# A change to a kernel

A Trainium2 kernel in raw Bass. Each change is traced through the code before it is run; then its result is given, and at the end why.

## The inputs

From the reference program:

~~~python
D_MODEL = 1024
BATCH = 1
SEQ = 128
DEPTH = 1
DEC_BATCH = 1
DEC_SEQ = 512
PAST_LEN = 128
GRID_W = 64
RMS_EPS = 1e-6
S5_WIDTH = D_MODEL // 2
S5_GROUP = 16
S5_GROUPS = S5_WIDTH // S5_GROUP
S5_STATE = 64
HG_HEADS = 4
HG_DK = 128
HG_DV = (D_MODEL // 2) // HG_HEADS
HG_WIDTH = HG_HEADS * HG_DV
HG_KW = HG_HEADS * HG_DK
HG_CHUNK = 64
N_EXPERTS = 16
N_GROUPS = 4
EXPERTS_PER_GROUP = N_EXPERTS // N_GROUPS
TOP_K = 2
D_FF = D_MODEL
MOE_BLOCK = 128
IN_COLS = S5_WIDTH + 3 * HG_KW + 2 * HG_WIDTH + 2 * D_MODEL
IN_SPLITS = (S5_WIDTH, S5_WIDTH + HG_KW, S5_WIDTH + 2 * HG_KW, S5_WIDTH + 3 * HG_KW,
             S5_WIDTH + 3 * HG_KW + HG_WIDTH, S5_WIDTH + 3 * HG_KW + 2 * HG_WIDTH,
             S5_WIDTH + 3 * HG_KW + 2 * HG_WIDTH + D_MODEL)
kernel_name = 'hybrid_s5_hgrn2_moe_diffusion_step'
~~~

The reference program's inputs, by name, type and shape:

~~~text
x_prompt: float32 [1, 128, 1024]
x_sample: float32 [1, 512, 1024]
state_s5_re: float32 [1, 1, 2, 32, 64]
state_s5_im: float32 [1, 1, 2, 32, 64]
state_hg: float32 [1, 1, 2, 4, 128, 128]
c: float32 [1, 1024]
c_ctx: float32 [1024]
w_ada: float32 [1, 1024, 6144]
b_ada: float32 [1, 6144]
norm1_w: float32 [1, 1024]
norm2_w: float32 [1, 1024]
w_in: float32 [1, 1024, 5120]
s5_lam_re: float32 [1, 2, 32, 64]
s5_lam_im: float32 [1, 2, 32, 64]
s5_log_step: float32 [1, 2, 32]
s5_b_re: float32 [1, 32, 64, 16]
s5_b_im: float32 [1, 32, 64, 16]
s5_c_re: float32 [1, 32, 16, 64]
s5_c_im: float32 [1, 32, 16, 64]
s5_d: float32 [1, 32, 16]
s5_w_glu: float32 [1, 512, 512]
s5_b_glu: float32 [1, 512]
hg_lb_logits: float32 [1, 2, 512]
hg_norm_w: float32 [1, 512]
w_br_s5: float32 [1, 512, 1024]
w_br_hg: float32 [1, 512, 1024]
w_out: float32 [1, 1024, 1024]
router_w: float32 [1024, 16]
router_b: float32 [16]
moe_w_gate: float32 [1, 16, 1024, 1024]
moe_w_up: float32 [1, 16, 1024, 1024]
moe_w_down: float32 [1, 16, 1024, 1024]
norm_f_w: float32 [1024]
~~~

## The kernel

This version passes the check below. Parts that the changes do not touch are left out, as marked.

~~~python
import numpy as np
import concourse.bass as bass
from concourse import mybir
from contextlib import ExitStack
F32 = mybir.dt.float32
I32 = mybir.dt.int32
U8 = mybir.dt.uint8
ALU = mybir.AluOpType
ACT = mybir.ActivationFunctionType
AX = mybir.AxisListType
P = 128
D = 1024
KD = D // P
SAMPLE = 512
PROMPT = 128
TOK = SAMPLE + PROMPT
HALF = TOK // 2
CH = TOK // P
SCH = SAMPLE // P
EPS = 1e-6
BLK = 8
NB = TOK // BLK
SB = SAMPLE // BLK
PB = PROMPT // BLK
GROUPS, STATE, GC = 32, 64, 16
PAIRS = GROUPS // 2
SLOT = 2 * 2 * PAIRS
KW = (2 * BLK - 1) * GC
TWO_PI = 6.283185307179586
MAGIC = 12582912.0
HEADS = 4
LEVELS = 7
TINY = 2.0 ** -60
EXPERTS, EGROUPS, EPG = 16, 4, 4
MB = 64
OVER = (2 * TOK - EXPERTS) // MB
NBLK = EXPERTS + OVER
X_ROWS = (NBLK + 1) * MB
Y_ROWS = NBLK * MB
DFF = 1024
KF = DFF // P
T_ADA1, T_U, T_Q, T_FF, T_FB, T_V, T_ADA2, T_GLU, T_ADA3, T_G, T_MERGE = 0, 16, 20, 24, 28, 32, 36, 54, 56, 70, 74
TILES = T_MERGE + 3 * KD
RING = 6
ADA_MID = T_GLU - T_ADA2
K_STEP = 10
SMALL = {}
# ... lines 48 to 54 left out
SMALL_COLS = _at
CONST = {"ident": (0, 128), "ones": (128, 128), "before": (256, 128), "reset_f": (384, 640), "reset_b": (1024, 640),
         "lower": (1664, 16), "eps": (1680, 1)}
CONST_COLS = 1696
def hybrid_step(nc, x_t, x_rows, pos_rows, small, const, masks, stream, w_out, norm_f, hg_state, router_w,
                w_gate, w_up, w_down, y_rows, s5_new, hg_new):
    ctx = ExitStack()
    with ctx:
        def sem(name):
            return ctx.enter_context(nc.semaphore(name))
        base = nc.sbuf_base
        base = (base + 63) // 64 * 64
        def at(name, offset, shape, dt=F32):
            return nc.alloc_sbuf_tensor_at(name, shape, dt, offset=base + offset)
        top = [0]
        def put(name, shape, dt=F32):
            size = 4 if dt != U8 else 1
            for n in shape[1:]:
                size *= n
            here = top[0]
            top[0] = (here + size + 63) // 64 * 64
            return at(name, here, shape, dt)
# ... lines 77 to 79 left out
        mod = put("mod", [P, 48, 2])
        csil = put("c_silu", [P, KD, 2])
        scale1 = put("norm_scale1", [P, KD, 2])
        scale2 = put("norm_scale2", [P, KD, 2])
# ... lines 84 to 86 left out
        gone = top[0]
# ... lines 88 to 97 left out
        h_t = put("h_t", [P, KD, TOK])
        ring0 = top[0]
        ring = put("weight_ring", [P, RING, KD, P])
        qs0 = top[0]
# ... lines 102 to 141 left out
        o_sq = at("o_squared", pool0 + 10240, [P, HEADS, P])
        orms = at("o_rms", pool0 + 12288, [P, HEADS, P])
        o_sb = at("o_sb", pool0 + 14336, [P, 2, HEADS, P])
        y_hg = at("y_hg", pool0 + 20480, [P, HEADS, TOK])
        merged = at("merged", qs0, [P, KD, TOK])
        gates = at("gates", qs0 + 20480, [P, 2, 2, 2, HALF])
        mtmp = at("merge_tmp", qs0 + 30720, [P, 2, HALF])
        diag = at("row_diag", qs0 + 33280, [P, 2, 512])
        a2_row = at("scale2_row", pool0, [P, 2, D])
        b2_row = at("shift2_row", pool0 + 8192, [P, 2, D])
        wo = at("w_out_sb", pool0 + 30720, [P, KD, D])
        xp = at("x_and_pos", pool0 + 63488, [P, 2, 2, D])
        x2 = at("x2", small_end, [P, CH, D])
        g2_row = at("gate2_row", ring0, [P, 2, D])
        nf_row = at("norm_f_row", ring0 + 8192, [P, D])
        g1_row = at("gate1_row", ring0 + 12288, [P, 2, D])
        h2 = at("h2", qs0 + 20480, [P, CH, D])
        h2_t = at("h2_t", qs0, [P, KD, TOK])
        zero = at("zero", end, [P, 512])
        assert base + end + 2048 <= nc.sbuf_usable_end
        rt = at("router_tiles", gone, [P, 24, CH * EXPERTS])
        rcmp = at("router_compare", gone + 24 * 320, [P, 2, CH * EXPERTS * EPG])
        rint = at("router_ints", gone + 24 * 320 + 2560, [P, 64], I32)
        rms2 = at("row_rms", gone + 24 * 320 + 2560 + 256, [P, 8 * CH])
        rw = at("router_w_sb", gone + 24 * 320 + 2560 + 448, [P, KD, EXPERTS])
        assert gone + 24 * 320 + 2560 + 448 + 512 <= small_end
        w_slot = [at(f"expert_w{s}", end - (s + 1) * 4096, [P, KD, P]) for s in range(3 * KF)]
        x_blk = at("x_block", qs0, [P, D])
        x_blk_t = at("x_block_t", qs0 + 4096, [P, KD, MB])
        act_t = at("act_t", qs0 + 8192, [P, KF, MB])
        y_blk = at("y_block", qs0 + 12288, [P, 512])
# ... lines 173 to 176 left out
        ps = ctx.enter_context(nc.psum_tensor("ps", [P, 8, 512], F32))
        def pair(job):
            n = job % 3
            return ps[:, 2 * n:2 * n + 2, 0:HALF]
        def pair_flat(job):
            n = job % 3
            return ps[:, 2 * n:2 * n + 2, :]
        def bank(job):
            return ps[:, 6 + job % 2, :]
        u_dram = nc.dram_tensor("u_scratch", [4, P, BLK, NB], F32, kind="Internal").ap()
        g_dram = nc.dram_tensor("g_scratch", [GROUPS, GC, BLK, NB], F32, kind="Internal").ap()
        x_sorted = nc.dram_tensor("x_sorted", [X_ROWS, D], F32, kind="Internal").ap()
        y_sorted = nc.dram_tensor("y_sorted", [Y_ROWS, D], F32, kind="Internal").ap()
# ... lines 190 to 193 left out
        tile_in = [sem(f"tile_in{s}") for s in range(RING)]
        tile_used = sem("tile_used")
        y_hg_ready = sem("y_hg_ready")
        wo_in = sem("wo_in")
# ... lines 198 to 228 left out
        x_blk_in = sem("x_blk_in")
# ... lines 230 to 249 left out
        e_exp = sem("e_exp")
        for_dve = sem("for_dve")
        node_ready = sem("node_ready")
        dve_took = sem("dve_took")
        osq_ready = sem("osq_ready")
        ss2_sum = sem("ss2_sum")
# ... lines 256 to 267 left out
        qd_ready = sem("qd_ready")
        merged_ready = sem("merged_ready")
        row_diag = sem("row_diag")
        sel_ready = sem("sel_ready")
        prod_ready = sem("prod_ready")
        n = 0
        A = {}
        for name, count in (("ss1", 1), ("u", 4), ("q", 4), ("gt", 8), ("x", 8), ("ff", 4), ("fb", 4), ("v", 5),
                            ("y", 4), ("glu", 4), ("kt", 10), ("g", 4), ("oss", 5), ("gate", 16), ("h2t", 5),
                            ("logit", 1)):
            A[name] = n
            n += count
        n = 0
        V = {}
        for name, count in (("ada1", 1), ("k", 4), ("ada2", 1), ("kv", 8), ("diag", 5), ("node", 14 * (CH + 1)), ("o", 5),
                            ("br", 32), ("row", 16), ("wo", 10), ("prefix", 1)):
            V[name] = n
            n += count
        def par(name):
            a, m = SMALL[name]
            return sm[:, a:a + m]
        def con(name):
            a, m = CONST[name]
            return cst[:, a:a + m]
        def bc(ap, axis, m):
            shape = list(ap.shape)
            return ap.unsqueeze(axis).broadcast_to(tuple(shape[:axis] + [m] + shape[axis:]))
        ident, ones = con("ident"), con("ones")
        TOTAL, DEST = NBLK, NBLK + 1
        START = DEST + 2 * CH
        STEPS = [(d, l) for d in range(2) for l in range(LEVELS)]
        ADA_AT = [16 + ADA_MID + (32 - ADA_MID) * s // len(STEPS) for s in range(len(STEPS) + 1)]
        block = ctx.enter_context(nc.Block())
        @block.sync
        def _(sp):
            sp.dma_start(sm[:, :], small).then_inc(small_in, 16)
            for s in range(RING):
                sp.dma_start(ring[:, s, :, :], stream[s, :, :, :]).then_inc(tile_in[s], 16)
                if s == 1:
                    sp.dma_start(x_tt[:, :, :], x_t).then_inc(x_in, 16)
                    sp.dma_start(cst[:, :], const).then_inc(const_in, 16)
            sp.dma_start(mask_f[:, :, :], masks).then_inc(masks_in, 16)
            with sp.Fori(1, TILES // RING) as i:
                for s in range(RING):
                    sp.wait_ge(tile_used, i * RING + (s - RING + 1))
                    sp.dma_start(ring[:, s, :, :], stream[bass.ds(i * RING + s, 1), :, :, :]
                                 .rearrange("a p k c -> p (a k) c")).then_inc(tile_in[s], 16)
            for t in range(TILES // RING * RING, TILES):
                sp.wait_ge(tile_used, t - RING + 1)
                sp.dma_start(ring[:, t % RING, :, :], stream[t, :, :, :]).then_inc(tile_in[t % RING], 16)
            sp.wait_ge(y_hg_ready, CH)
            sp.dma_start(wo[:, :, :], w_out).then_inc(wo_in, 16)
            sp.wait_ge(hg_out, 32)
            for c in range(2):
                sp.dma_start(xp[:, c, 0, :], x_rows[c, :, :]).then_inc(xp_in[c], 16)
                sp.dma_start(xp[:, c, 1, :], pos_rows[c, :, :]).then_inc(xp_in[c], 16)
            sp.wait_ge(tile_used, TILES)
            sp.dma_start(nf_row[:, :], norm_f[0:1, :].partition_broadcast(P)).then_inc(norm_f_in, 16)
            for c in range(2, CH):
# ... lines 327 to 354 left out
        def dest(c, j):
            return rint[:, DEST + CH * j + c:DEST + 1 + CH * j + c]
        def toeplitz(eng, which, loaded):
            for s in which:
                lo = (BLK - 1 - s) * GC
                for r in range(4):
                    eng.dma_start(wt[s * GC:(s + 1) * GC, r, :, :],
                                  kc[r * 32:r * 32 + GC, :, lo:lo + P]).then_inc(loaded, 16)
# ... lines 363 to 365 left out
            def done(ins):
                steps[0] += 1
                ins.then_inc(pool_step, 1)
                pool.wait_ge(pool_step, steps[0])
# ... lines 370 to 439 left out
        def _(act):
# ... lines 441 to 455 left out
            nc.scalar.activation(rms[:, :, :], pair(A["ss1"]), ACT.Sqrt, scale=1.0 / D, bias=eps)\
                .then_inc(act_took, 1)
            def take(job, out, func, src=None, **kw):
                act.wait_ge(for_act, job + 1)
                nc.scalar.activation(out, pair(job) if src is None else src, func, **kw).then_inc(act_took, 1)
            def halves(ap):
                return ap.rearrange("p (a t) -> p a t", a=2)
# ... lines 463 to 513 left out
            def exp_in_place(n):
                act.wait_ge(e_sub, n)
                nc.scalar.activation(ex[:, :, :], ex[:, :, :], ACT.Exp).then_inc(e_exp, 1)
# ... lines 517 to 519 left out
            for n in range(10):
                d, c = divmod(n, CH)
                if n == CH:
                    act.wait_ge(for_dve, V["kv"] + 4)
                job = A["kt"] + n
                take(job, kd_t[:, c, :, :].rearrange("p h d -> p (h d)"), ACT.Copy, pair_flat(job)[:, 0, :])
# ... lines 526 to 529 left out
                nc.scalar.activation(ex[:, :, :], (ff if d == 0 else fb)[:, :, :], ACT.Exp).then_inc(e_exp, 1)
            act.wait_ge(node_ready, len(STEPS))
            for m in range(4):
                take(A["g"] + m, halves(g_hg[:, m, :]), ACT.Silu)
            for c in range(CH):
                act.wait_ge(dve_took, V["o"] + c + 1)
                nc.scalar.activation(o_sq[:, :, :], o_sb[:, c % 2, :, :], ACT.Square).then_inc(osq_ready, 1)
                if c >= 1:
                    act.wait_ge(y_hg_ready, c)
                job = A["oss"] + c
                take(job, orms[:, :, :].rearrange("p h t -> p (h t)"), ACT.Sqrt, pair_flat(job)[:, 0, :],
                     scale=1.0 / P, bias=eps)
            for m in range(KD):
                for w in range(2):
                    if m >= 2:
                        act.wait_ge(dve_took, V["br"] + 4 * (m - 2) + 2 * w + 2)
                    take(A["gate"] + 2 * m + w, gates[:, m % 2, w, :, :], ACT.Sigmoid)
            for c in range(CH):
                act.wait_ge(x2_ready, c + 1)
                nc.scalar.activation(h2[:, c, :], x2[:, c, :], ACT.Square, accum_out=rms2[:, c:c + 1])\
                    .then_inc(ss2_sum, 1)
                act.wait_ge(ss2_sum, c + 1)
                nc.scalar.activation(rms2[:, 8 + c:9 + c], rms2[:, c:c + 1], ACT.Sqrt, scale=1.0 / D, bias=eps)\
                    .then_inc(ss2_ready, 1)
            for c in range(CH):
                job = A["h2t"] + c
                act.wait_ge(for_act, job + 1)
                nc.scalar.activation(h2_t[:, :, c * P:(c + 1) * P].rearrange("p (a k) t -> p a k t", a=2),
                                     pair_flat(job).rearrange("p a (k t) -> p a k t", t=P), ACT.Copy)\
                    .then_inc(act_took, 1)
            take(A["logit"], rt[:, 0, :], ACT.Sigmoid, pair_flat(A["logit"])[:, 0, 0:CH * EXPERTS])
            act.wait_ge(route_ready, 1)
            blocks = act.value_load(rint[0:1, TOTAL:TOTAL + 1], min_val=EXPERTS, max_val=NBLK)
            def copy_x():
                nc.scalar.activation(x_blk_t[:, :, :].rearrange("p k t -> p (k t)"), ps[:, 6, :], ACT.Copy)\
                    .then_inc(xt_copied, 1)
# ... lines 566 to 583 left out
        def _(dve):
            steps = [0]
            vec = nc.vector
            def note(ins):
                steps[0] += 1
                ins.then_inc(dve_step, 1)
            def settle():
                dve.wait_ge(dve_step, steps[0])
            def done(ins):
                note(ins)
                settle()
            def took(ins, job):
                ins.then_inc(dve_took, 1)
                dve.wait_ge(dve_took, job + 1)
            def pos_add():
                xs = x_tt[:, :, 0:SAMPLE].rearrange("p k (r c) -> p k r c", c=64)
                row = bc(par("pos_row").rearrange("p (k r) -> p k r", r=8), 3, 64)
                col = bc(par("pos_col").rearrange("p (k c) -> p k c", c=64), 2, 8)
                for k in range(4):
                    vec.tensor_tensor(xs[:, k, :, :], xs[:, k, :, :], row[:, k, :, :], ALU.add)
                    last = vec.tensor_tensor(xs[:, 4 + k, :, :], xs[:, 4 + k, :, :], col[:, k, :, :], ALU.add)
                last.then_inc(x_ready, 1)
            def norm2(c):
                cv = 0 if c < SCH else 1
                dve.wait_ge(ss2_ready, c + 1)
                done(vec.reciprocal(rms2[:, 8 + c:9 + c], rms2[:, 8 + c:9 + c]))
                done(vec.scalar_tensor_tensor(h2[:, c, :], x2[:, c, :], rms2[:, 8 + c:9 + c], a2_row[:, cv, :],
                                                    ALU.mult, ALU.mult))
                vec.tensor_tensor(h2[:, c, :], h2[:, c, :], b2_row[:, cv, :], ALU.add).then_inc(h2_ready, 1)
            def final(c):
                dve.wait_ge(fss_ready, c + 1)
                if c == 0:
                    dve.wait_ge(norm_f_in, 16)
                done(vec.reciprocal(rms2[:, 24 + c:25 + c], rms2[:, 24 + c:25 + c]))
                vec.scalar_tensor_tensor(fin[c][:, :], fin[c][:, :], rms2[:, 24 + c:25 + c], nf_row[:, :], ALU.mult,
                                               ALU.mult).then_inc(fin_ready, 1)
# ... lines 620 to 631 left out
            for part in (6.28125, 0.0019340515136718750, 1.2556659146e-06):
                done(vec.scalar_tensor_tensor(ang, kk, -part, ang, ALU.mult, ALU.add))
            vec.tensor_scalar(ang, ang, 3.1415925, -3.1415925, ALU.min, ALU.max).then_inc(angle_ready, 1)
            dve.wait_ge(lb_exp, 1)
            done(vec.reciprocal(lb1[:, :], lb[:, :]))
# ... lines 637 to 709 left out
            def vectors(job, j0, count):
                dve.wait_ge(for_dve, job + 1)
                bias = bc(par("b_ada")[:, j0:j0 + count], 2, 2)
                src = bank(job)[:, 0:2 * count].rearrange("p (j v) -> p j v", v=2)
                took(vec.tensor_tensor(mod[:, j0:j0 + count, :], src, bias, ALU.add), job)
# ... lines 715 to 729 left out
            def take_kernels():
                for n in range(4):
                    job = V["k"] + n
                    dve.wait_ge(for_dve, job + 1)
                    src = bank(job).rearrange("p (j d c) -> p j d c", j=2, d=2)
                    cols = kc[:, 4 * (n // 2) + n % 2:4 * (n // 2) + n % 2 + 3:2, :]
                    note(vec.tensor_copy(cols[:, :, 0:P], src[:, :, 1, :]))
                    note(vec.tensor_copy(cols[:, :, P:KW], src[:, :, 0, GC:P]))
                    settle()
                    mid = cols[:, :, P - GC:P]
                    took(vec.tensor_tensor(mid, mid, src[:, :, 0, 0:GC], ALU.add), job)
                vec.tensor_tensor(kc[:, :, P - GC:P], kc[:, :, P - GC:P], dmat[:, :, :], ALU.add).then_inc(kc_ready, 1)
# ... lines 742 to 804 left out
            for m in range(4):
# ... lines 806 to 808 left out
                gate = sig_glu[:, :, :].rearrange("p a n -> p (a n)").rearrange("p (t b) -> p t b", t=BLK)
                vec.tensor_tensor(out, src, gate, ALU.mult).then_inc(glu_used, 1)
            dve.wait_ge(glu_used, 4)
            vec.nop().then_inc(y_s5_ready, 1)
# ... lines 813 to 825 left out
            for n in range(8):
                d, c = divmod(n, 4)
                c = (0, 1, 2, SCH)[c] if d == 0 else (3, 2, 1, SCH)[c]
                job = V["kv"] + n
                dve.wait_ge(for_dve, job + 1)
                src = bank(job).rearrange("p (h v) -> p h v", h=HEADS)
                if c == SCH:
# ... lines 833 to 842 left out
            def take_diag():
                for c in range(CH):
                    job = V["diag"] + c
                    dve.wait_ge(for_dve, job + 1)
                    took(vec.tensor_tensor(att[:, c, :, :], bank(job).rearrange("p (h t) -> p h t", h=HEADS),
                                           bc(ident, 1, HEADS), ALU.mult), job)
            def take_nodes(s):
# ... lines 850 to 853 left out
                def queries(ap):
                    return ap.rearrange("p (h n w c) -> p h n w c", h=HEADS, w=2, c=half)[:, :, :, side, :]
                for c in range(CH):
                    job = V["node"] + s * (CH + 1) + c
                    dve.wait_ge(for_dve, job + 1)
                    of = mask[:, d * LEVELS + l, :].rearrange("p (n w c) -> p n w c", w=2, c=half)[:, :, side, :]
                    vec.copy_predicated(queries(att[:, c, :, :].rearrange("p h t -> p (h t)")), bc(of, 1, HEADS),
                                        queries(bank(job))).then_inc(dve_took, 1)
            def take_vectors(s):
                vectors(V["node"] + s * (CH + 1) + CH, ADA_AT[s], ADA_AT[s + 1] - ADA_AT[s])
            for s, (d, l) in enumerate(STEPS):
                half = (P // 2) >> l
                f_all, k_all = (ff, kf) if d == 0 else (fb, kb)
                def nodes(t):
                    return t[:, :, :].rearrange("p h t -> p (h t)").rearrange("p (n w c) -> p n w c", w=2, c=half)
                b, e, x, kv, qv = nodes(f_all), nodes(ex), nodes(node_x[s % 2]), nodes(k_all), nodes(q)
                n = HEADS * TOK // (2 * half)
# ... lines 871 to 891 left out
            take_vectors(len(STEPS) - 1)
            dve.wait_ge(dve_took, V["node"] + (CH + 1) * len(STEPS))
            note(vec.scalar_tensor_tensor(scale2[:, :, :], mod[:, 32:40, :], 1.0, bc(par("norm2"), 2, 2), ALU.add,
                                          ALU.mult))
            vec.nop().then_inc(att_ready, 1)
# ... lines 897 to 903 left out
            def finish(c):
                dve.wait_ge(act_took, A["oss"] + c + 1)
                done(vec.reciprocal(orms[:, :, :], orms[:, :, :]))
                done(vec.tensor_tensor(o_sb[:, c % 2, :, :], o_sb[:, c % 2, :, :], orms[:, :, :], ALU.mult))
                for h in range(HEADS):
                    last = vec.scalar_tensor_tensor(y_hg[:, h, c * P:(c + 1) * P], o_sb[:, c % 2, h, :],
                                                    par("hg_norm")[:, h:h + 1], g_hg[:, h, c * P:(c + 1) * P],
                                                    ALU.mult, ALU.mult)
                last.then_inc(y_hg_ready, 1)
                dve.wait_ge(y_hg_ready, c + 1)
            for c in range(CH):
                job = V["o"] + c
                dve.wait_ge(for_dve, job + 1)
                took(vec.tensor_copy(o_sb[:, c % 2, :, :], bank(job).rearrange("p (h t) -> p h t", h=HEADS)), job)
                if c >= 1:
                    finish(c - 1)
            finish(CH - 1)
            for m in range(KD):
                for w in range(2):
                    dve.wait_ge(act_took, A["gate"] + 2 * m + w + 1)
                    for a in range(2):
                        job = V["br"] + 4 * m + 2 * w + a
                        dve.wait_ge(for_dve, job + 1)
                        out = mtmp[:, a, :] if w == 0 else merged[:, m, a * HALF:(a + 1) * HALF]
                        took(vec.tensor_tensor(out, bank(job)[:, 0:HALF], gates[:, m % 2, w, a, :], ALU.mult), job)
                vec.tensor_tensor(merged[:, m, :], merged[:, m, :], mtmp[:, :, :].rearrange("p a t -> p (a t)"),
                                  ALU.add).then_inc(merged_ready, 1)
                dve.wait_ge(merged_ready, m + 1)
            ROWS = ((g1_row, mod[:, 16:24, :]), (a2_row, scale2[:, :, :]), (b2_row, mod[:, 24:32, :]),
                    (g2_row, mod[:, 40:48, :]))
            def make_diag(n):
                src = ROWS[n // 4][1][:, 4 * (n % 2):4 * (n % 2) + 4, n // 2 % 2]
                vec.tensor_tensor(diag[:, n % 2, :].rearrange("p (k t) -> p k t", k=4), bc(ident, 1, 4), bc(src, 2, P),
                                  ALU.mult).then_inc(row_diag, 1)
            dve.wait_ge(tile_used, TILES)
            make_diag(0)
            for n in range(16):
                if n + 1 < 16:
                    make_diag(n + 1)
                job = V["row"] + n
                dve.wait_ge(for_dve, job + 1)
                took(vec.tensor_copy(ROWS[n // 4][0][:, n // 2 % 2, 512 * (n % 2):512 * (n % 2) + 512], bank(job)),
                     job)
            for c in range(CH):
                cv = 0 if c < SCH else 1
                dve.wait_ge(xp_in[c % 2], 32 * (c // 2) + (32 if c < SCH else 16))
                if c < SCH:
                    done(vec.tensor_tensor(xp[:, c % 2, 0, :], xp[:, c % 2, 0, :], xp[:, c % 2, 1, :], ALU.add))
                for half in range(2):
                    job = V["wo"] + 2 * c + half
                    cols = slice(512 * half, 512 * half + 512)
                    dve.wait_ge(for_dve, job + 1)
                    took(vec.tensor_tensor(x2[:, c, cols], bank(job), g1_row[:, cv, cols], ALU.mult), job)
                vec.tensor_tensor(x2[:, c, :], x2[:, c, :], xp[:, c % 2, 0, :], ALU.add).then_inc(x2_ready, 1)
                if c >= 1:
                    norm2(c - 1)
            norm2(CH - 1)
            def tile3(n, m=EXPERTS):
                return rt[:, n, 0:CH * m].rearrange("p (c e) -> p c e", c=CH)
            N_SC, N_SEL, N_RANK, N_GS, N_GR, N_M, N_W, N_D5, N_POS, N_CAR, N_CNT, N_OV, N_INC, N_OB, N_START, \
                N_AFTER, N_ROW, N_T1, N_T2, N_A, N_B = range(21)
# ... lines 965 to 967 left out
            def ranks(out, vals, groups):
                other = vals.unsqueeze(2).broadcast_to((P, groups, EPG, EPG))
                own = vals.unsqueeze(3).broadcast_to((P, groups, EPG, EPG))
                c1, c2 = cmp1[:, 0:groups, :, :], cmp2[:, 0:groups, :, :]
                note(vec.tensor_tensor(c1, other, own, ALU.is_gt))
                done(vec.tensor_tensor(c2, other, own, ALU.is_equal))
                done(vec.tensor_tensor(c2, c2, bc(lower, 1, groups), ALU.mult))
                done(vec.tensor_tensor(c1, c1, c2, ALU.add))
                done(vec.tensor_reduce(out, c1, AX.X, ALU.add))
# ... lines 977 to 993 left out
            done(vec.tensor_tensor(tile3(N_W), tile3(N_W), bc(rt[:, N_D5, 0:5], 2, EXPERTS), ALU.mult))
            job = V["prefix"]
            dve.wait_ge(for_dve, job + 1)
            pre = bank(job)
            note(vec.tensor_copy(rt[:, N_T2, :], pre[:, 80:160]))
            took(vec.tensor_copy(rt[:, N_POS, :], pre[:, 0:80]), job)
            settle()
            for c in range(1, CH):
# ... lines 1002 to 1010 left out
            for j in range(2, TOK // MB):
                done(vec.scalar_tensor_tensor(ov, cnt, float(j * MB), ov, ALU.is_gt, ALU.add))
            done(vec.tensor_tensor_scan(inc, ones[:, 0:16], ov, 0.0, ALU.mult, ALU.add))
            done(vec.tensor_tensor(ob, inc, ov, ALU.subtract))
            note(vec.tensor_tensor(start, ob, par("count")[:, 0:EXPERTS], ALU.add))
# ... lines 1016 to 1020 left out
            done(vec.tensor_tensor(rt[:, N_B, :], rt[:, N_ROW, :], rt[:, N_M, :], ALU.mult))
            note(vec.tensor_reduce(rt[:, N_D5, 0:5], tile3(N_A), AX.X, ALU.min))
            done(vec.tensor_reduce(rt[:, N_D5, 5:10], tile3(N_B), AX.X, ALU.max))
            for j, n in enumerate((N_A, N_B)):
                done(vec.tensor_tensor(tile3(n), tile3(n), bc(rt[:, N_D5, 5 * j:5 * j + 5], 2, EXPERTS), ALU.is_equal))
                done(vec.tensor_tensor(rt[:, n, :], rt[:, n, :], rt[:, N_W, :], ALU.mult))
                done(vec.tensor_reduce(rt[:, N_GS, 20 + 5 * j:25 + 5 * j], tile3(n), AX.X, ALU.add))
            note(vec.tensor_copy(rint[:, DEST:DEST + 2 * CH], rt[:, N_D5, 0:10]))
            own = bc(par("count")[:, 0:NBLK], 2, EXPERTS)
            r1 = rcmp[:, :, :].rearrange("p a n -> p (a n)")[:, 0:NBLK * EXPERTS].rearrange("p (j e) -> p j e", j=NBLK)
            done(vec.tensor_tensor(r1, own, bc(after, 1, NBLK), ALU.is_ge))
            done(vec.tensor_reduce(rt[:, N_T1, 0:NBLK], r1, AX.X, ALU.add))
            note(vec.tensor_copy(rint[:, 0:NBLK], rt[:, N_T1, 0:NBLK]))
            note(vec.tensor_copy(rint[:, TOTAL:TOTAL + 1], after[:, EXPERTS - 1:EXPERTS]))
            done(vec.tensor_scalar(rint[:, START:START + EXPERTS], start, -1.0, None, ALU.add))
            vec.nop().then_inc(route_ready, 1)
            blocks = dve.value_load(rint[0:1, TOTAL:TOTAL + 1], min_val=EXPERTS, max_val=NBLK)
            with dve.Fori(0, NBLK) as i:
                with dve.If(i < blocks):
                    for f in range(KF):
                        dve.wait_ge(silu_ready, i * KF + f + 1)
                        vec.tensor_tensor(act_t[:, f, :], silu[:, f % 2, :], ps[:, 2 + f % 2, 0:MB], ALU.mult)\
                            .then_inc(prod_ready, 1)
                    dve.wait_ge(down_done, i * KF + KF)
                    dve.wait_ge(y_free, i + 1)
                    vec.tensor_copy(y_blk[:, :], ps[:, 4, :]).then_inc(y_copied, 1)
                dve.nop()
            w_of = rt[:, N_GS, 20:30]
            for c in range(CH):
                cv = 0 if c < SCH else 1
                dve.wait_ge(got_in[c], 32)
                done(vec.tensor_scalar(got[2 * c][:, :], got[2 * c][:, :], w_of[:, c:c + 1], None, ALU.mult))
                done(vec.scalar_tensor_tensor(got[2 * c][:, :], got[2 * c + 1][:, :], w_of[:, 5 + c:6 + c],
                                              got[2 * c][:, :], ALU.mult, ALU.add))
                done(vec.tensor_tensor(got[2 * c][:, :], got[2 * c][:, :], g2_row[:, cv, :], ALU.mult))
                vec.tensor_tensor(fin[c][:, :], got[2 * c][:, :], x2[:, c, :], ALU.add).then_inc(x3_ready, 1)
                if c >= 1:
# ... lines 1058 to 1060 left out
        def _(pe):
            mm = nc.tensor.matmul
            def act_bank(job):
                if job >= 3:
                    pe.wait_ge(act_took, job - 2)
            def dve_bank(job):
                if job >= 2:
                    pe.wait_ge(dve_took, job - 1)
            owed = [0]
            def free_tiles(n=1):
                owed[0] += n
            def first(ins):
                if owed[0]:
                    ins.then_inc(tile_used, owed[0])
                    owed[0] = 0
            def tile(t):
                pe.wait_ge(tile_in[t % RING], 16 * (t // RING + 1))
                return ring[:, t % RING, :, :]
            def project(job, t, used=1):
                act_bank(job)
                w = tile(t)
                for k in range(KD):
                    for a in range(2):
                        last = mm(pair(job)[:, a, :], w[:, k, :], h_t[:, k, a * HALF:(a + 1) * HALF],
                                  start=(k == 0), stop=(k == KD - 1))
                        if k == 0 and a == 0:
                            first(last)
                last.then_inc(for_act, 1)
                free_tiles(used)
            def vectors(job, t0, count):
                dve_bank(job)
                for j in range(count):
                    last = vector_tile(job, j, t0 + j)
                last.then_inc(for_dve, 1)
            def vector_tile(job, j, t):
                w = tile(t)
                for k in range(KD):
                    last = mm(bank(job)[:, 2 * j:2 * j + P], w[:, k, :], bc(csil[:, k, :], 1, P // 2),
                              start=(k == 0), stop=(k == KD - 1))
                    if k == 0:
                        first(last)
                free_tiles()
                return last
            def head_squares(c):
                job = A["oss"] + c
                pe.wait_ge(osq_ready, c + 1)
                act_bank(job)
                nc.tensor.matmul(pair_flat(job)[:, 0, :], ones, o_sq[:, :, :].rearrange("p h t -> p (h t)"), start=True,
                                 stop=True).then_inc(for_act, 1)
            pe.wait_ge(c_ready, 1)
            vectors(V["ada1"], T_ADA1, 16)
# ... lines 1112 to 1150 left out
            for n in range(4):
# ... lines 1152 to 1154 left out
                for jj in range(2):
                    j = 4 * (n // 2) + 2 * jj + g2
                    rows = slice(g2 * STATE, (g2 + 1) * STATE)
                    for d in range(2):
                        for r in range(4):
                            pr = 4 * (j // 2) + r
                            for ri in range(2):
# ... lines 1162 to 1165 left out
                                if ri == 0:
                                    first(last)
                last.then_inc(for_dve, 1)
            for m in range(4):
                project(A["fb"] + m, T_FB + m)
# ... lines 1171 to 1227 left out
            for d in range(2):
                pe.wait_ge(kd_ready, d + 1)
                for c in range(CH):
                    job = A["kt"] + d * CH + c
                    act_bank(job)
                    for h in range(HEADS):
                        last = nc.tensor.transpose(pair_flat(job)[:, 0, h * P:(h + 1) * P],
                                                   node_x[d][:, h, c * P:(c + 1) * P], ident)
                        if h == 0:
                            first(last)
                    last.then_inc(for_act, 1)
                pe.wait_ge(act_took, A["kt"] + (d + 1) * CH)
                for n, c in enumerate((0, 1, 2, SCH) if d == 0 else (3, 2, 1, SCH)):
                    job = V["kv"] + 4 * d + n
                    dve_bank(job)
                    for h in range(HEADS):
                        last = mm(bank(job)[:, h * P:(h + 1) * P], kd_t[:, c, h, :], v[:, c, h * P:(h + 1) * P],
                                  start=True, stop=True)
                    last.then_inc(for_dve, 1)
            pe.wait_ge(diag_ready, 1)
            for c in range(CH):
                job = V["diag"] + c
                dve_bank(job)
                for h in range(HEADS):
                    last = mm(bank(job)[:, h * P:(h + 1) * P], node_x[1][:, h, c * P:(c + 1) * P],
                              q[:, h, c * P:(c + 1) * P], start=True, stop=True)
                last.then_inc(for_dve, 1)
            for s in range(len(STEPS)):
                pe.wait_ge(node_ready, s + 1)
                x = node_x[s % 2]
                for c in range(CH):
                    job = V["node"] + s * (CH + 1) + c
                    dve_bank(job)
                    for h in range(HEADS):
                        both = x[:, h, c * P:(c + 1) * P]
                        last = mm(bank(job)[:, h * P:(h + 1) * P], both, both, start=True, stop=True)
                        if c == 0 and h == 0:
                            first(last)
                    last.then_inc(for_dve, 1)
                vectors(V["node"] + s * (CH + 1) + CH, T_ADA3 - 16 - ADA_MID + ADA_AT[s], ADA_AT[s + 1] - ADA_AT[s])
            for m in range(4):
# ... lines 1269 to 1272 left out
            for c in range(CH):
                job = V["o"] + c
                dve_bank(job)
                for h in range(HEADS):
                    out = bank(job)[:, h * P:(h + 1) * P]
                    last = mm(out, v[:, c, h * P:(h + 1) * P], att[:, c, h, :], start=True, stop=(c == SCH))
                    if c == 0 and h == 0:
                        first(last)
                    if c < SCH:
                        for d in range(2):
                            last = mm(out, st[:, d, c, h, :], node_x[d][:, h, c * P:(c + 1) * P], start=False,
                                      stop=(d == 1))
                last.then_inc(for_dve, 1)
                if c >= 1:
                    head_squares(c - 1)
            head_squares(CH - 1)
            pe.wait_ge(y_s5_ready, 1)
            for m in range(KD):
                for w in range(2):
                    project(A["gate"] + 2 * m + w, T_MERGE + 3 * m + 2 * w, used=1 - w)
                    if m == 0 and w == 0:
                        pe.wait_ge(y_hg_ready, CH)
                    br = tile(T_MERGE + 3 * m + 1)
                    y = y_s5 if w == 0 else y_hg
                    for a in range(2):
                        job = V["br"] + 4 * m + 2 * w + a
                        dve_bank(job)
                        for k in range(4):
                            last = mm(bank(job)[:, 0:HALF], br[:, 4 * w + k, :], y[:, k, a * HALF:(a + 1) * HALF],
                                      start=(k == 0), stop=(k == 3))
                            if k == 0:
                                first(last)
                        last.then_inc(for_dve, 1)
                    free_tiles(2 * w)
            pe.wait_ge(for_dve, V["row"])
            pe.nop().then_inc(tile_used, owed[0])
            for n in range(16):
                job = V["row"] + n
                pe.wait_ge(row_diag, n + 1)
                dve_bank(job)
                mm(bank(job), ones, diag[:, n % 2, :], start=True, stop=True).then_inc(for_dve, 1)
            pe.wait_ge(wo_in, 16)
            pe.wait_ge(merged_ready, KD)
            for c in range(CH):
                for half in range(2):
                    job = V["wo"] + 2 * c + half
                    dve_bank(job)
                    for k in range(KD):
                        last = mm(bank(job), merged[:, k, c * P:(c + 1) * P], wo[:, k, 512 * half:512 * half + 512],
                                  start=(k == 0), stop=(k == KD - 1))
                    last.then_inc(for_dve, 1)
            for c in range(CH):
                job = A["h2t"] + c
                pe.wait_ge(h2_ready, c + 1)
                act_bank(job)
                for k in range(KD):
                    last = nc.tensor.transpose(pair_flat(job)[:, k // 4, (k % 4) * P:(k % 4 + 1) * P],
                                               h2[:, c, k * P:(k + 1) * P], ident)
                last.then_inc(for_act, 1)
            pe.wait_ge(rw_in, 16)
            job = A["logit"]
            act_bank(job)
            pe.wait_ge(act_took, A["h2t"] + CH)
            for c in range(CH):
                for k in range(KD):
                    last = mm(pair_flat(job)[:, 0, c * EXPERTS:(c + 1) * EXPERTS], h2_t[:, k, c * P:(c + 1) * P],
                              rw[:, k, :], start=(k == 0), stop=(k == KD - 1))
            last.then_inc(for_act, 1)
            pe.wait_ge(sel_ready, 1)
            job = V["prefix"]
            dve_bank(job)
            mm(bank(job)[:, 0:80], con("before"), rt[:, 5, :], start=True, stop=True)
            mm(bank(job)[:, 80:160], ones, rt[:, 5, :], start=True, stop=True).then_inc(for_dve, 1)
            pe.wait_ge(route_ready, 1)
            blocks = pe.value_load(rint[0:1, TOTAL:TOTAL + 1], min_val=EXPERTS, max_val=NBLK)
            def transpose_x():
                for k in range(KD):
                    last = nc.tensor.transpose(ps[:, 6, k * MB:(k + 1) * MB], x_blk[0:MB, k * P:(k + 1) * P],
                                               ident[0:MB, 0:MB])
                last.then_inc(xt_done, 1)
            pe.wait_ge(x_blk_in, 16)
            transpose_x()
            with pe.Fori(0, NBLK) as i:
                with pe.If(i < blocks):
                    e = pe.value_load(rint[0:1, bass.ds(i, 1)], min_val=0, max_val=EXPERTS - 1)
                    pe.wait_ge(xt_copied, i + 1)
                    def down(f):
                        pe.wait_ge(prod_ready, i * KF + f + 1)
                        pe.wait_ge(dn_in[f], e * 16 + 16)
                        if f == 0:
                            pe.wait_ge(y_copied, i + 1)
                        for half in range(2):
                            last = mm(ps[MB * half:MB * half + MB, 4, :], act_t[:, f, :],
                                      w_slot[3 * f + 2][:, 4 * half:4 * half + 4, :].rearrange("p k c -> p (k c)"),
                                      start=(f == 0), stop=(f == KF - 1))
                        last.then_inc(down_done, 1)
                    for f in range(KF):
# ... lines 1370 to 1374 left out
                        for w in range(2):
                            for k in range(KD):
                                for g in range(2):
                                    cols = slice(64 * g, 64 * g + 64)
                                    last = mm(ps[cols, 2 * w + f % 2, 0:MB], w_slot[3 * f + w][:, k, cols],
                                              x_blk_t[:, k, :], start=(k == 0), stop=(k == KD - 1))
                        last.then_inc(gu_done, 1)
# ... lines 1382 to 1387 left out
def _tiles(w, n):
    k = w.shape[0] // P
    return w.reshape(k, P, n, P).transpose(2, 1, 0, 3)
def _constants():
    cst = np.zeros((P, CONST_COLS), np.float32)
    cst[:, 0:128] = np.eye(P)
    cst[:, 128:256] = 1.0
    cst[:, 256:384] = np.triu(np.ones((P, P)), 1)
    t = np.arange(TOK)
    cst[:, 384:1024] = (t % P != 0)
    cst[:, 1024:1664] = (t % P != P - 1)
    cst[:, 1664:1680] = np.tril(np.ones((EPG, EPG)), -1).reshape(-1)
    cst[:, 1680] = EPS
    masks = np.zeros((P, 2 * LEVELS, P), np.float32)
# ... lines 1402 to 1408 left out
def _positions():
    quarter = D // 4
    grid_w = 64
    omega = (np.float32(1.0) / (np.float32(10000.0) ** (np.arange(quarter, dtype=np.float32) / np.float32(quarter))))
    def embed(n):
        ang = np.arange(n, dtype=np.float32)[:, None] * omega[None, :].astype(np.float32)
        return np.concatenate([np.sin(ang), np.cos(ang)], axis=-1).astype(np.float32)
    row, col = embed(SAMPLE // grid_w), embed(grid_w)
    full = np.concatenate([np.repeat(row, grid_w, axis=0), np.tile(col, (SAMPLE // grid_w, 1))], axis=-1)
    return row, col, full
def kernel(**inputs):
# ... lines 1420 to 1423 left out
    row, col, full = _positions()
    cst, masks = _constants()
    def by_state(x):
        return x.reshape(2, PAIRS, 2, STATE).transpose(2, 3, 0, 1).reshape(P, 32)
    def by_pair(x):
        return x.reshape(PAIRS, 2, STATE, GC).transpose(1, 2, 0, 3).reshape(P, PAIRS * GC)
    small = np.zeros((P, SMALL_COLS), np.float32)
    def fill(name, x):
        at, n = SMALL[name]
        small[:, at:at + n] = x
# ... lines 1434 to 1457 left out
    fill("id16", np.tile(np.concatenate([np.eye(GC), np.zeros((GC, GC))]), (4, 1)))
# ... lines 1459 to 1463 left out
    br = np.concatenate([_tiles(a["w_br_s5"][0], KD), _tiles(a["w_br_hg"][0], KD)], axis=2)
# ... lines 1465 to 1467 left out
    def expert_cols(w):
        return np.ascontiguousarray(w.reshape(EXPERTS, KD, P, KF, P).transpose(0, 3, 2, 1, 4))
# ... lines 1470 to 1488 left out
    for name, x in ins.items():
        x = np.ascontiguousarray(x)
        arrays["in_" + name] = x
        args.append(nc.dram_tensor("in_" + name, x.shape, mybir.dt.from_np(x.dtype), kind="ExternalInput").ap())
    for name, shape in outs.items():
        args.append(nc.dram_tensor("out_" + name, shape, F32, kind="ExternalOutput").ap())
# ... lines 1495 to 1502 left out
~~~

## The check

Each version is built for the chip and then run in the instruction-level simulator with its race detector on. The run must end, and the outputs must be finite and agree with the reference within bounds. A version can fail by a data race, a semaphore race, a deadlock, NaN or inf, wrong values, a read of memory that it has not written, or a refusal by the build. The simulator fills memory that was never written with NaN and refuses most reads of bytes that still belong to an earlier tile. The race detector takes semaphore waits and drains, with what follows from them, as order. Queue order serves between TensorE's matmuls and transposes, except in the row-tile case below; on another engine it does not order a compute instruction's write after an earlier compute instruction's read, whatever the distance. It also counts as data races, when nothing orders them, two engines on one PSUM bank and 32-partition quadrant, reads included; two matmuls from different row tiles of one tiling mode into one bank and quadrant; and two Pool instructions in which different Q7 cores both read or both write the same 16 partitions, the cores being counted from each operand's start partition. A wait on an engine's compute instruction covers its earlier compute instructions. Most reads of SBUF or PSUM bytes last written under another tensor's name are refused, padding included.

## Change 1, to the kernel above

~~~diff
--- before.py
+++ after.py
@@ -154,7 +154,8 @@
         x2 = at("x2", small_end, [P, CH, D])
         g2_row = at("gate2_row", ring0, [P, 2, D])
         nf_row = at("norm_f_row", ring0 + 8192, [P, D])
-        g1_row = at("gate1_row", ring0 + 12288, [P, 2, D])
+        g1_row = at("gate1_row", gone, [P, 2, D])
+        diag2 = at("row_diag2", ring0 + 12288, [P, 2, 512])
         h2 = at("h2", qs0 + 20480, [P, CH, D])
         h2_t = at("h2_t", qs0, [P, KD, TOK])
         zero = at("zero", end, [P, 512])
@@ -280,7 +281,7 @@
         n = 0
         V = {}
         for name, count in (("ada1", 1), ("k", 4), ("ada2", 1), ("kv", 8), ("diag", 5), ("node", 14 * (CH + 1)), ("o", 5),
-                            ("br", 32), ("row", 16), ("wo", 10), ("prefix", 1)):
+                            ("br", 44), ("wo", 10), ("prefix", 1), ("row", 4)):
             V[name] = n
             n += count
         def par(name):
@@ -295,6 +296,11 @@
         ident, ones = con("ident"), con("ones")
         TOTAL, DEST = NBLK, NBLK + 1
         START = DEST + 2 * CH
+        IN_MERGE = 12
+        def br_job(q, a):
+            return V["br"] + 2 * q + min(q, IN_MERGE) + a
+        def row_job(n):
+            return br_job(n, 2) if n < IN_MERGE else V["row"] + n - IN_MERGE
         STEPS = [(d, l) for d in range(2) for l in range(LEVELS)]
         ADA_AT = [16 + ADA_MID + (32 - ADA_MID) * s // len(STEPS) for s in range(len(STEPS) + 1)]
         block = ctx.enter_context(nc.Block())
@@ -542,7 +548,7 @@
             for m in range(KD):
                 for w in range(2):
                     if m >= 2:
-                        act.wait_ge(dve_took, V["br"] + 4 * (m - 2) + 2 * w + 2)
+                        act.wait_ge(dve_took, br_job(2 * (m - 2) + w, 1) + 1)
                     take(A["gate"] + 2 * m + w, gates[:, m % 2, w, :, :], ACT.Sigmoid)
             for c in range(CH):
                 act.wait_ge(x2_ready, c + 1)
@@ -918,32 +924,34 @@
                 if c >= 1:
                     finish(c - 1)
             finish(CH - 1)
+            ROWS = ((g1_row, mod[:, 16:24, :]), (a2_row, scale2[:, :, :]), (b2_row, mod[:, 24:32, :]),
+                    (g2_row, mod[:, 40:48, :]))
+            def make_diag(n):
+                src = ROWS[n // 4][1][:, 4 * (n % 2):4 * (n % 2) + 4, n // 2 % 2]
+                to = diag if n < IN_MERGE else diag2
+                vec.tensor_tensor(to[:, n % 2, :].rearrange("p (k t) -> p k t", k=4), bc(ident, 1, 4), bc(src, 2, P),
+                                  ALU.mult).then_inc(row_diag, 1)
+            def take_row(n):
+                job = row_job(n)
+                dve.wait_ge(for_dve, job + 1)
+                took(vec.tensor_copy(ROWS[n // 4][0][:, n // 2 % 2, 512 * (n % 2):512 * (n % 2) + 512], bank(job)), job)
+            make_diag(0)
             for m in range(KD):
                 for w in range(2):
                     dve.wait_ge(act_took, A["gate"] + 2 * m + w + 1)
                     for a in range(2):
-                        job = V["br"] + 4 * m + 2 * w + a
+                        job = br_job(2 * m + w, a)
                         dve.wait_ge(for_dve, job + 1)
                         out = mtmp[:, a, :] if w == 0 else merged[:, m, a * HALF:(a + 1) * HALF]
                         took(vec.tensor_tensor(out, bank(job)[:, 0:HALF], gates[:, m % 2, w, a, :], ALU.mult), job)
+                    n = 2 * m + w
+                    if n < IN_MERGE:
+                        take_row(n)
+                        if n + 1 < IN_MERGE:
+                            make_diag(n + 1)
                 vec.tensor_tensor(merged[:, m, :], merged[:, m, :], mtmp[:, :, :].rearrange("p a t -> p (a t)"),
                                   ALU.add).then_inc(merged_ready, 1)
                 dve.wait_ge(merged_ready, m + 1)
-            ROWS = ((g1_row, mod[:, 16:24, :]), (a2_row, scale2[:, :, :]), (b2_row, mod[:, 24:32, :]),
-                    (g2_row, mod[:, 40:48, :]))
-            def make_diag(n):
-                src = ROWS[n // 4][1][:, 4 * (n % 2):4 * (n % 2) + 4, n // 2 % 2]
-                vec.tensor_tensor(diag[:, n % 2, :].rearrange("p (k t) -> p k t", k=4), bc(ident, 1, 4), bc(src, 2, P),
-                                  ALU.mult).then_inc(row_diag, 1)
-            dve.wait_ge(tile_used, TILES)
-            make_diag(0)
-            for n in range(16):
-                if n + 1 < 16:
-                    make_diag(n + 1)
-                job = V["row"] + n
-                dve.wait_ge(for_dve, job + 1)
-                took(vec.tensor_copy(ROWS[n // 4][0][:, n // 2 % 2, 512 * (n % 2):512 * (n % 2) + 512], bank(job)),
-                     job)
             for c in range(CH):
                 cv = 0 if c < SCH else 1
                 dve.wait_ge(xp_in[c % 2], 32 * (c // 2) + (32 if c < SCH else 16))
@@ -1034,6 +1042,11 @@
             note(vec.tensor_copy(rint[:, TOTAL:TOTAL + 1], after[:, EXPERTS - 1:EXPERTS]))
             done(vec.tensor_scalar(rint[:, START:START + EXPERTS], start, -1.0, None, ALU.add))
             vec.nop().then_inc(route_ready, 1)
+            make_diag(IN_MERGE)
+            for n in range(IN_MERGE, 16):
+                if n + 1 < 16:
+                    make_diag(n + 1)
+                take_row(n)
             blocks = dve.value_load(rint[0:1, TOTAL:TOTAL + 1], min_val=EXPERTS, max_val=NBLK)
             with dve.Fori(0, NBLK) as i:
                 with dve.If(i < blocks):
@@ -1286,6 +1299,11 @@
                 if c >= 1:
                     head_squares(c - 1)
             head_squares(CH - 1)
+            def spread(n):
+                job = row_job(n)
+                pe.wait_ge(row_diag, n + 1)
+                dve_bank(job)
+                mm(bank(job), ones, (diag if n < IN_MERGE else diag2)[:, n % 2, :], start=True, stop=True).then_inc(for_dve, 1)
             pe.wait_ge(y_s5_ready, 1)
             for m in range(KD):
                 for w in range(2):
@@ -1295,7 +1313,7 @@
                     br = tile(T_MERGE + 3 * m + 1)
                     y = y_s5 if w == 0 else y_hg
                     for a in range(2):
-                        job = V["br"] + 4 * m + 2 * w + a
+                        job = br_job(2 * m + w, a)
                         dve_bank(job)
                         for k in range(4):
                             last = mm(bank(job)[:, 0:HALF], br[:, 4 * w + k, :], y[:, k, a * HALF:(a + 1) * HALF],
@@ -1304,13 +1322,10 @@
                                 first(last)
                         last.then_inc(for_dve, 1)
                     free_tiles(2 * w)
-            pe.wait_ge(for_dve, V["row"])
+                    if 2 * m + w < IN_MERGE:
+                        spread(2 * m + w)
+            pe.wait_ge(for_dve, br_job(15, 1) + 1)
             pe.nop().then_inc(tile_used, owed[0])
-            for n in range(16):
-                job = V["row"] + n
-                pe.wait_ge(row_diag, n + 1)
-                dve_bank(job)
-                mm(bank(job), ones, diag[:, n % 2, :], start=True, stop=True).then_inc(for_dve, 1)
             pe.wait_ge(wo_in, 16)
             pe.wait_ge(merged_ready, KD)
             for c in range(CH):
@@ -1343,7 +1358,10 @@
             dve_bank(job)
             mm(bank(job)[:, 0:80], con("before"), rt[:, 5, :], start=True, stop=True)
             mm(bank(job)[:, 80:160], ones, rt[:, 5, :], start=True, stop=True).then_inc(for_dve, 1)
+            for n in range(IN_MERGE, 16):
+                spread(n)
             pe.wait_ge(route_ready, 1)
+            pe.wait_ge(dve_took, row_job(15) + 1)
             blocks = pe.value_load(rint[0:1, TOTAL:TOTAL + 1], min_val=EXPERTS, max_val=NBLK)
             def transpose_x():
                 for k in range(KD):
~~~

### Trace

1. The hunks in order.
   - Allocation: `g1_row` (8192 B) moves from `ring0 + 12288` to `gone`. New `diag2` (4096 B) sits at `ring0 + 12288`.
   - Job table: "br" becomes 44 jobs, then "wo" 10, "prefix" 1, "row" 4.
   - Helpers `IN_MERGE`, `br_job`, `row_job`.
   - ACT: the `dve_took` threshold guarding `gates`.
   - DVE merge: rows 0..11 are made and taken inside the merge. The old row block goes, with `dve.wait_ge(tile_used, TILES)`.
   - DVE after `route_ready`: rows 12..15.
   - PE: `spread` in the merge for n < 12, a changed `for_dve` wait, rows 12..15 after the prefix, and a new `dve_took` wait before the expert phase.

2. Job numbers. ada1 0, k 1..4, ada2 5, kv 6..13, diag 14..18, node 19..102, o 103..107, so `V["br"]` = 108. `br_job(0,0..1)` = 108, 109 and `row_job(0)` = 110. q=1 gives 111, 112 and row 113. q=11 gives 141, 142 and row 143. q=12 gives 144, 145 and q=15 gives 150, 151. "wo" is 152..161, "prefix" 162, rows 12..15 are 163..166. Every number is used once, and both PE and DVE walk them in this order. `for_dve` gains one per job, so the wait on `br_job(15,1) + 1` = 152 matches the count exactly.

3. PSUM banks 6 and 7 by parity. Row 0 is job 110, bank 6. `dve_bank(110)` waits for `dve_took` >= 109, so job 108, the last user of bank 6, has been taken. Job 111 (bank 7) waits for 110, so 109 is taken. At the switch: job 144 (bank 6) waits for 143, covering 142. Job 163 (bank 7) waits for 162, covering wo job 161. Job 164 (bank 6) waits for 163, covering the prefix, whose `took` is on the second copy and so covers the first. Each output is 512 fp32, one bank, with `start=True`. No PE write meets a DVE read in one bank.

4. Can the merge lock up? DVE issues `make_diag(0)` first. PE does project, two branch jobs, then `spread(0)` on `row_diag` >= 1. DVE takes 108, 109, 110, then makes diag 1. PE's `spread(1)` needs `row_diag` 2, which needs only `spread(0)`. At n=11 the last in-merge row is taken and no diag 12 is made. q=12..15 contain no spread. `spread(12)` waits for `row_diag` 13, issued after the routing arithmetic, which needs from PE only the logits and prefix, both already queued ahead. After `make_diag(12)`, DVE makes 13 and takes 163. No cycle.

5. Does ACT overwrite `gates` early? For m=2, w=0 the threshold is `br_job(0,1) + 1` = 110, after both products of q=0. For m=7, w=1 it is `br_job(11,1)+1` = 143, job 142. Both are the exact last readers of that slot.

6. Diag slots. `make_diag(n + 1)` in the merge follows `take_row(n)`, whose `for_dve` wait covers `spread(n)` and hence the last reader `spread(n-1)`. In the tail, `make_diag(14)` comes before `take_row(13)` but after `take_row(12)`, which covers `spread(12)`, the last reader of slot 0. Sources: `mod` was completed under `dve.wait_ge(dve_took, V["node"] + (CH + 1) * len(STEPS))`. `scale2` was only `note`d. Is it settled before `make_diag(4)`? The `done` calls in `finish` wait for `dve_step` at its full count, which includes it.

7. `diag` bytes: `qs0` + 33280..37376. `merged` ends at 20480, `gates` at 30720, `mtmp` at 33280. Nothing named in the merge overlaps. The earlier owner's PE reads for the o jobs are before `for_dve` 108, which DVE has waited for, and its own reads of `g_hg` end at `y_hg_ready`. Later `h2` (20480..40960) covers it, but ACT writes after `x2_ready`, which follows wo jobs and all of `spread(0..11)`.

8. Row destinations during the merge. `a2_row` is `pool0` 0..8192, `b2_row` 8192..16384. `b2_row` covers `o_sq` (10240), `orms` (12288) and part of `o_sb` (14336..18432). Those are last read in `finish(4)`, closed by `y_hg_ready` 5. `y_hg` at 20480..30720 is clear, `wo` starts at 30720. What of bytes 0..10240: could `y_s5` lie there, still read by PE at m=2 when `a2_row` is written? The address of `y_s5` is in omitted lines, so this stays open. The printed lines show no overlap.

9. `g1_row`: `gone` 0..8192. `rt` takes 0..7680 and `rcmp` 7680..10240, so it aliases both. `rint` at 10240, `rms2` at 10496 and `rw` at 10688 are clear. Last read of `g1_row` is the c=4 product, before `x2_ready` 5. The first printed `rt` write is ACT's logit sigmoid, behind `x2_ready` 5; DVE's router writes follow `took` of job 161. What lived at `gone` before is in omitted lines 88 to 97. Its ordering against the write at m=0 cannot be read here.

10. Removed `tile_used` wait. It guarded ring bytes for the old `g1_row` and `g2_row`. Rows 0..11 no longer touch the ring. `g2_row` (`ring0` 0..8192) and `diag2` (12288..16384) are written after DVE has waited for prefix job 162, later than all PE ring reads. PE had waited on each `tile_in`, so the ring DMAs are also ordered. `nf_row` at 8192..12288 touches neither and its DMA keeps its own `tile_used` wait. Do the expert weights reach `diag2`? The slots form one run of 98304 B below `end`, and live alongside `x_blk` through `y_blk` at `qs0`..+14336, so their bottom is above the ring.

11. `tile_used` counting. `spread` does not call `first`, so `owed` stays until the next tile matmul or the nop. The total is still TILES.

12. Same-engine DVE reads. Merged products are closed by `took`, and the inserted copy and diag touch neither `mtmp` nor `merged`. The add then ends on `merged_ready`. The rows are read by x2 and `norm2` after their own `took` waits, and `g2_row` after 167.

13. Expert phase. `transpose_x` writes bank 6, and row 15 is job 166, bank 6. `pe.wait_ge(dve_took, row_job(15) + 1)` = 167 orders the copy before it. ACT's `copy_x` follows `xt_done` in purpose; its wait is in omitted lines, unaltered by the diff.

14. Operand rules. The new operands are the old shapes: fp32 matmul of 512 columns to PSUM, DVE copy PSUM to SBUF. Space does not grow.

15. Weighing. Every printed count, bank and alias closes. The riskiest accesses are the `g1_row` write at `gone` and the `a2_row` write at `pool0` during the merge. For the first, the printed aliases are closed by ACT's `x2_ready` wait; prior owners of both are unseen. Should either hold `y_s5`, PE would read overwritten bytes and the version would fail. The forecast is a pass.

Verdict before the run: it passes the check (chance of passing: 77 in 100).

### Result

The version passed the check.

## Why change 1 passed

A near version failed with a data race:

~~~text
PsumBankConflict: PSUM bank conflict (core 0): PE WRITE(ps) and the earlier DVE READ(ps) both use PSUM bank 6, partitions 0-31, and nothing orders them: the earlier instruction is DVE instruction #838 and engine PE is only synchronized with DVE instructions through #836.
Prior Instruction I-2595 : DVE TensorCopy wait:S[for_dve]>=167 out=[dt.float32@gate2_row_115_set+1536:[[2048, 128], [1, 512]]] in=[dt.float32@ps_set+3072:[[4096, 128], [1, 512]]]  update:S[dve_took]++1
[cut]
~~~

From that version to this one:

~~~diff
--- before.py
+++ after.py
@@ -1362,4 +1362,5 @@
                 spread(n)
             pe.wait_ge(route_ready, 1)
+            pe.wait_ge(dve_took, row_job(15) + 1)
             blocks = pe.value_load(rint[0:1, TOTAL:TOTAL + 1], min_val=EXPERTS, max_val=NBLK)
             def transpose_x():
~~~

The easiest place to break is the handover of PSUM bank 6 to the expert phase. Rows 12 to 15 now run after `vec.nop().then_inc(route_ready, 1)`, so `route_ready` no longer covers the last DVE read of a bank. Row 15 is job 166, bank 6 + 166 % 2 = 6. `transpose_x` then writes `ps[:, 6, ...]`.

The near version lacks only `pe.wait_ge(dve_took, row_job(15) + 1)`. Its message names the DVE copy waiting for `for_dve` >= 167, into `gate2_row` at +1536, which is `take_row(15)`, #838. The PE writer is not named and is likely `transpose_x`. PE's last order came from `spread(15)`: `dve_bank(166)` asks only for `dve_took` 165, and `row_diag` 16 is `make_diag(15)`, likely #836, followed by the copies of rows 14 and 15. The added wait is for 167, the increment of job 166's copy.

In the kernel before the change, the `took` of the prefix job (166 in that numbering) preceded `route_ready`, and no bank job followed it, so that semaphore sufficed.

The deciding rule comes from the message and the stated check, and the PSUM page of the Trainium skill agrees: two engines on one bank and quadrant must be ordered, a read against a write included.

On a chip. No chip run of this version is shown, and a pass in the simulator leaves that open.

The trace in hindsight. The forecast was right. Step 13 decided it: job 166 is in bank 6, and the wait for 167 stands before `transpose_x`.

Step 8 is false where it says `o_sq`, `orms` and `o_sb` "are last read in `finish(4)`". `o_sq` is last read by PE in `head_squares(4)`; the `act_took` wait opening `finish(4)` covers that read.

Steps 7, 8 and 9 rested on left-out lines for the earlier owners of the `diag`, `pool0` and `gone` bytes, step 10 for `end`, and step 13 for the wait before `copy_x`. The pass settles the doubts over `y_s5` and the old owner of `gone` in the simulator only. Step 15 ranked those above the bank 6 handover, where the near version failed.

To carry over. When PSUM jobs are moved past the semaphore that opened the next phase, check that the next phase's first write to each bank waits for the moved job's last read, since a two-bank rotation wait covers only the job two back.
